# A change to a kernel

A Trainium2 kernel in raw Bass for eight cores. Each change is traced through the code before it is run; then its result is given, and at the end why.

## The reference

~~~python
import math
import jax, jax.numpy as jnp
from jax import lax
import numpy as np
D_MODEL = 1024
BATCH = 32
SEQ = 2048
DEPTH = 1
MIX_WIDTH = D_MODEL
POOL_WIDTH = MIX_WIDTH // 2
POOL_WINDOWS = (2, 4, 8, 16)
POOL_GROUPS = len(POOL_WINDOWS)
POOL_CH = POOL_WIDTH // POOL_GROUPS
SGU_WIDTH = MIX_WIDTH - POOL_WIDTH
SGU_HEADS = 4
SGU_HD = SGU_WIDTH // SGU_HEADS
CHUNK = 128
IN_COLS = POOL_WIDTH + 2 * SGU_WIDTH
D_FF = int(math.ceil((8 * D_MODEL / 3) / 256) * 256)
LN_EPS = 1e-5
DEEPNORM_ALPHA = float((2.0 * DEPTH) ** 0.25)
DEEPNORM_BETA = float((8.0 * DEPTH) ** -0.25)
kernel_name = "hybrid_pool_sgu_deepnorm_layer"
def layer_norm(x, g, b):
    xf = x.astype(jnp.float32)
    mu = jnp.mean(xf, axis=-1, keepdims=True)
    var = jnp.mean(jnp.square(xf - mu), axis=-1, keepdims=True)
    out = (xf - mu) * lax.rsqrt(var + LN_EPS)
    return (out * g.astype(jnp.float32) + b.astype(jnp.float32)).astype(x.dtype)
def causal_multiscale_pool(xp):
    S = xp.shape[1]
    xf = xp.astype(jnp.float32)
    cs0 = jnp.pad(jnp.cumsum(xf, axis=1), ((0, 0), (1, 0), (0, 0)))
    pos = jnp.arange(1, S + 1, dtype=jnp.int32)
    outs = []
    for g, w in enumerate(POOL_WINDOWS):
        sl = slice(g * POOL_CH, (g + 1) * POOL_CH)
        c = cs0[..., sl]
        lower = jnp.pad(c, ((0, 0), (w - 1, 0), (0, 0)))[:, :S]
        cnt = jnp.minimum(pos, w).astype(jnp.float32)[None, :, None]
        outs.append((c[:, 1:] - lower) / cnt - xf[..., sl])
    return jnp.stack(outs, axis=2)
def spatial_gating(z, ln_g, ln_b, w_s, b_s):
    B, S, _ = z.shape
    u, v = z[..., :SGU_WIDTH], z[..., SGU_WIDTH:]
    v = layer_norm(v, ln_g, ln_b)
    v = v.reshape(B, S // CHUNK, CHUNK, SGU_HEADS, SGU_HD)
    mask = jnp.tril(jnp.ones((CHUNK, CHUNK), dtype=w_s.dtype))
    ws = w_s * mask[None]
    mixed = jnp.einsum('hts,bnshd->bnthd', ws, v)
    mixed = mixed + jnp.transpose(b_s)[None, None, :, :, None]
    return u * mixed.reshape(B, S, SGU_WIDTH)
def swiglu_ffn(h, w_gate_up, w_down):
    gu = jnp.einsum('bsd,df->bsf', h, w_gate_up)
    gate, up = gu[..., :D_FF], gu[..., D_FF:]
    return jnp.einsum('bsf,fd->bsd', jax.nn.silu(gate) * up, w_down)
def setup_inputs(seed: int = 0) -> dict:
    key = jax.random.key(seed)
    ks = jax.random.split(key, 16)
    f32 = jnp.float32
    def nrm(k, shape, scale):
        return jax.random.normal(k, shape, f32) * scale
    return {
        "x": jax.random.normal(ks[0], (BATCH, SEQ, D_MODEL), f32),
        "w_in": nrm(ks[1], (DEPTH, D_MODEL, IN_COLS), D_MODEL ** -0.5),
        "pool_w": nrm(ks[2], (DEPTH, POOL_GROUPS, POOL_CH, POOL_CH), POOL_CH ** -0.5),
        "pool_scale": 1.0 + nrm(ks[3], (DEPTH, POOL_WIDTH), 0.1),
        "sgu_ln_g": 1.0 + nrm(ks[4], (DEPTH, SGU_WIDTH), 0.01),
        "sgu_ln_b": nrm(ks[5], (DEPTH, SGU_WIDTH), 0.01),
        "sgu_w": nrm(ks[6], (DEPTH, SGU_HEADS, CHUNK, CHUNK), CHUNK ** -0.5),
        "sgu_b": 1.0 + nrm(ks[7], (DEPTH, SGU_HEADS, CHUNK), 0.01),
        "w_out": nrm(ks[8], (DEPTH, MIX_WIDTH, D_MODEL), MIX_WIDTH ** -0.5 * DEEPNORM_BETA),
        "ln1_g": 1.0 + nrm(ks[9], (DEPTH, D_MODEL), 0.01),
        "ln1_b": nrm(ks[10], (DEPTH, D_MODEL), 0.01),
        "w_gate_up": nrm(ks[11], (DEPTH, D_MODEL, 2 * D_FF), D_MODEL ** -0.5),
        "w_down": nrm(ks[12], (DEPTH, D_FF, D_MODEL), D_FF ** -0.5 * DEEPNORM_BETA),
        "ln2_g": 1.0 + nrm(ks[13], (DEPTH, D_MODEL), 0.01),
        "ln2_b": nrm(ks[14], (DEPTH, D_MODEL), 0.01),
    }
def reference(x, w_in, pool_w, pool_scale, sgu_ln_g, sgu_ln_b, sgu_w, sgu_b,
              w_out, ln1_g, ln1_b, w_gate_up, w_down, ln2_g, ln2_b):
    B, S, _ = x.shape
    alpha = jnp.asarray(DEEPNORM_ALPHA, dtype=x.dtype)
    for l in range(DEPTH):
        proj = jnp.einsum('bsd,dc->bsc', x, w_in[l])
        xp = proj[..., :POOL_WIDTH]
        zg = jax.nn.gelu(proj[..., POOL_WIDTH:], approximate=False)
        pooled = causal_multiscale_pool(xp)
        pool_out = jnp.einsum('bsgc,gcd->bsgd', pooled, pool_w[l].astype(jnp.float32))
        pool_out = (pool_out.reshape(B, S, POOL_WIDTH) * pool_scale[l]).astype(x.dtype)
        sgu_out = spatial_gating(zg, sgu_ln_g[l], sgu_ln_b[l], sgu_w[l], sgu_b[l])
        mix = jnp.concatenate([pool_out, sgu_out], axis=-1)
        mix = jnp.einsum('bsc,cd->bsd', mix, w_out[l])
        h = layer_norm(alpha * x + mix, ln1_g[l], ln1_b[l])
        x = layer_norm(alpha * h + swiglu_ffn(h, w_gate_up[l], w_down[l]), ln2_g[l], ln2_b[l])
    return x
~~~

## The kernel

This version passes the check below. Parts that the changes do not touch are left out, as marked.

~~~python
import numpy as np
from contextlib import ExitStack
import concourse.bass as bass
import concourse.mybir as mybir
from concourse.bass_utils import run_bass_kernel_spmd
F32 = mybir.dt.float32
F16 = mybir.dt.float16
AF = mybir.ActivationFunctionType
ALU = mybir.AluOpType
N_CORES = 8
D = 1024
SEQ = 2048
TOK = 4 * SEQ
T = 1024
NT = TOK // T
DFF = 2816
NJ = DFF // 128
NH = NJ // 2
ALPHA = float(2.0 ** 0.25)
EPS = 1e-5
# ... lines 21 to 23 left out
def span(region, lo, hi):
    return [(region, i) for i in range(lo // GRAN, (hi + GRAN - 1) // GRAN)]
class Sched:
# ... lines 27 to 31 left out
        self.eng, self.fn, self.dur, self.kind, self.nbytes = [], [], [], [], []
        self.deps = []
        self.last_write = {}
        self.reads = {}
# ... lines 36 to 65 left out
    def task(self, eng, fn, reads=(), writes=(), excl=(), dur=0.2):
        return self._add(eng, fn, list(reads) + list(excl), list(writes) + list(excl), dur, "op", 0)
    def dma(self, q, out, in_, reads=(), writes=(), nbytes=524288, is_out=False):
        def fn(e):
            return e.dma_start(out=out, in_=in_)
        t = self._add(q, fn, list(reads), list(writes), 0.1 if q == "sp" else 1.0, "dma", nbytes)
        if is_out:
            self.out_dmas.append(t)
        return t
# ... lines 75 to 78 left out
    def schedule(self):
# ... lines 80 to 90 left out
        due = [0.0] * n
# ... lines 92 to 110 left out
        while count < n:
# ... lines 112 to 144 left out
            for u in users[t]:
                left[u] -= 1
                lat = self.LAT if (self.eng[u] != e or self.kind[t] == "dma") else 0.05
                ready[u] = max(ready[u], fin + lat)
# ... lines 149 to 154 stand in the diff
    def build(self, eng_sems, dma_sems):
        pos = {}
# ... lines 157 to 174 left out
        for e in self.ENGS:
            waited = {}
            prog = []
            for t in self.order[e]:
# ... lines 179 to 188 left out
                if self.kind[t] == "dma" and sem_last[t][1] > 0:
# ... lines 190 to 193 left out
                for k, (sem, val) in best.items():
                    waited[k] = val
                    prog.append(("wait", sem, val))
                prog.append(("op", self.fn[t], pos[t][0], 1 if self.kind[t] == "op" else 16))
            self.prog[e] = prog
        last = {}
        for t in self.out_dmas:
            sem, val = pos[t]
            if id(sem) not in last or last[id(sem)][1] < val:
                last[id(sem)] = (sem, val)
        for sem, val in last.values():
            self.prog["sp"].append(("wait", sem, val))
# ... lines 206 to 211 left out
def build_nc():
    nc = bass.Bass("TRN2", target_bir_lowering=False)
    def din(name, shape):
        return nc.dram_tensor(name, list(shape), F32, kind="ExternalInput").ap()
# ... lines 216 to 225 left out
    w_outp_d = din("w_outp", [128, 4, D])
# ... lines 227 to 233 left out
    w_gu_d = din("w_gate_up", [NJ, 128, 2048])
# ... lines 235 to 237 left out
    out_d = nc.dram_tensor("out", [TOK, D], F32, kind="ExternalOutput").ap()
    scr_gu = nc.dram_tensor("scr_gu", [NJ, 128, 3584], F16, kind="Internal").ap()
    scr_dn = nc.dram_tensor("scr_dn", [7, 128, NH * 512], F16, kind="Internal").ap()
    scr_in = nc.dram_tensor("scr_in", [6, 128, 2048], F16, kind="Internal").ap()
    scr_out = nc.dram_tensor("scr_out", [4, 128, 2048], F16, kind="Internal").ap()
    with ExitStack() as es:
        def sb(name, shape, dt):
            return es.enter_context(nc.sbuf_tensor("sb_" + name, list(shape), dt))
        aR = sb("a", [128, 2 * NJ * 512], F16)
        hT = sb("hT", [128, 7 * 2048], F16)
        H = sb("h", [128, 12, D], F32)
        M = sb("mix", [128, 8, T], F16)
        XS = sb("xs", [128, 8192], F16)
        ring = sb("ring", [128, 7 * 2048], F16)
        g1B = sb("g1B", [128, D], F32)
        b1B = sb("b1B", [128, D], F32)
        g2B = sb("g2B", [128, D], F32)
        b2B = sb("b2B", [128, D], F32)
        Bsg = sb("Bsg", [128, 4, 128], F32)
        wsT = sb("wsT", [128, 4, 128], F16)
        ident = sb("ident", [128, 128], F16)
        g1T = sb("g1T", [128, 8], F32)
        b1T = sb("b1T", [128, 8], F32)
        sgT = sb("sgT", [128, 4], F32)
        scaleT = sb("scaleT", [128, 4], F32)
# ... lines 263 to 269 stand in the diff
        ps = es.enter_context(nc.psum_tensor("ps", [128, 8, 512], F32))
        eng_sems = {e: es.enter_context(nc.semaphore("sem_" + e)) for e in Sched.ENGS}
        dma_sems = {"sp": [es.enter_context(nc.semaphore(f"dsem_sp{i}")) for i in range(24)],
                    "pool": [es.enter_context(nc.semaphore(f"dsem_pool{i}")) for i in range(12)]}
        S = Sched()
        def fv(region, byte_lo, n):
            return region[:, byte_lo // 2: byte_lo // 2 + 2 * n].bitcast(F32)
        def hv(region, byte_lo, n):
            return region[:, byte_lo // 2: byte_lo // 2 + n]
        def bk(b):
            return [("ps", b)]
        def D1(n):
            return 0.15 + n / 960.0
        def D2(n):
            return 0.07 + n / 1920.0
        def A1(n, ptr=0, acc=0):
            return 0.18 + n / 1200.0 + 0.093 * ptr + 0.1 * acc
        def mm(items, bank_i, rd, ncol=512, wr=()):
            def f(t):
                for o, l, r, s0, s1 in items:
                    ins = t.matmul(o, lhsT=l, rhs=r, start=s0, stop=s1, skip_group_check=True)
                return ins
            S.task("pe", f, reads=rd, writes=wr, excl=bk(bank_i), dur=len(items) * (0.216 if ncol == 512 else 0.056))
        def tt(out, in0, in1, op, rd, wr, dur, excl=(), eng="dve"):
            S.task(eng, lambda v: v.tensor_tensor(out=out, in0=in0, in1=in1, op=op),
                   reads=rd, writes=wr, excl=excl, dur=dur)
        def stt(out, in0, scalar, in1, op0, op1, rd, wr, dur, excl=(), accum=None):
            def f(v):
                if accum is None:
                    return v.scalar_tensor_tensor(out=out, in0=in0, scalar=scalar, in1=in1, op0=op0, op1=op1)
                return v.scalar_tensor_tensor(out=out, in0=in0, scalar=scalar, in1=in1, op0=op0, op1=op1,
                                              accum_out=accum)
            S.task("dve", f, reads=rd, writes=wr, excl=excl, dur=dur + (0.1 if accum is not None else 0))
        def ts(out, in0, s1, s2, op0, op1, rd, wr, dur, eng="dve", excl=()):
            S.task(eng, lambda v: v.tensor_scalar(out=out, in0=in0, scalar1=s1, scalar2=s2, op0=op0, op1=op1),
                   reads=rd, writes=wr, dur=dur, excl=excl)
        def act(out, in_, func, rd, wr, dur, excl=(), bias=None, scale=None, accum=None):
            def f(a):
                kw = {}
                if bias is not None:
                    kw["bias"] = bias
                if scale is not None:
                    kw["scale"] = scale
                if accum is not None:
                    kw["accum_out"] = accum
                return a.activation(out=out, in_=in_, func=func, **kw)
            S.task("act", f, reads=rd, writes=wr, excl=excl, dur=dur)
        def load(dst, src, name, q="sp", nbytes=None, rd=()):
            S.dma(q, dst, src, reads=rd, writes=name, nbytes=nbytes or 65536)
        XW = 16384
        KX = [span("xs", 0, XW)]
        def x_keys(half):
            return [("xs", i) for k in range(8)
                    for i in range((k * 2048 + half * 1024) // GRAN, (k * 2048 + half * 1024 + 1024) // GRAN)]
        Xv = XS[:, :].rearrange("p (k t) -> p k t", k=8)
        def load_x(mt):
            if mt >= NT:
# ... lines 327 to 333 stand in the diff
            ring_n[0] += 1
            return s
        def rk(s, lo=0, hi=4096):
            return span("ring", s * 4096 + lo, s * 4096 + hi)
        def rw(s, lo=0, hi=2048):
            return ring[:, s * 2048 + lo: s * 2048 + hi]
        def chunk_load(src, n, key, cast=False):
            s = ring_slot()
            S.dma("pool" if cast else "sp", rw(s, 0, n), src, reads=[] if cast else key if type(key) is list else [key],
                  writes=rk(s, 0, 2 * n), nbytes=256 * n * (2 if cast else 1))
            return s
        def row_slot(mt, b):
            if b >= 4:
                return b
            return b if mt % 2 == 0 else 8 + b
        def hk(s, dh=None):
            if dh is None:
                return span("h", s * 4096, s * 4096 + 4096)
            return span("h", s * 4096 + dh * 2048, s * 4096 + dh * 2048 + 2048)
        def load_rows(mt, b):
            s = row_slot(mt, b)
# ... lines 355 to 368 stand in the diff
            stt(H[:, s, :], H[:, s, :], st[:, row, 5:6], bB[:], ALU.mult, ALU.add,
                hk(s) + [("st", row, 5), bk_], hk(s), 1.28)
        A_HALF = NJ * 1024
        def ak(lo, hi):
# ... lines 373 to 389 stand in the diff
            return span("mix", k * 2048 + lo * 2, k * 2048 + hi * 2)
        HB = {"B11": 0, "B21": 1, "B22": 2, "T1": 3, "T2": 4, "T3": 5, "T4": 6}
# ... lines 392 to 398 left out
        def bank():
            b = bank_i[0] % 8
            bank_i[0] += 1
            return b
# ... lines 403 to 405 left out
        def fetch_in(mt, c):
            if mt == 0:
                in_chunks[c] = chunk_load(w_in_d[c], 2048, None, cast=True)
            elif mt == 1:
                s = in_chunks[c]
                S.dma("sp", scr_in[c], rw(s), reads=rk(s, 0, 4096) + [("ev", 0, 20 + 2 * c)], writes=[("scr_in", c)])
                return s
# ... lines 413 to 418 stand in the diff
            load(scaleT[:], scaleT_d, ["scaleT"], nbytes=2048)
            load(cw[:], cw_d, ["cw"], nbytes=32768)
            load(g1T[:], g1T_d, ["g1T"], nbytes=4096)
            load(b1T[:], b1T_d, ["b1T"], nbytes=4096)
            load(fv(hT, 0, 512).rearrange("p (h t) -> p h t", h=4), sguwT_d, span("hT", 0, 2048), nbytes=262144)
            load(fv(hT, 2048, 512).rearrange("p (h t) -> p h t", h=4), maskT_d, span("hT", 2048, 4096), nbytes=262144)
# ... lines 425 to 431 stand in the diff
            tt(wsT[:].rearrange("p h t -> p (h t)"), fv(hT, 0, 512), fv(hT, 2048, 512), ALU.mult,
               span("hT", 0, 4096), ["wsT"], D1(512))
# ... lines 434 to 437 left out
        def setup_late():
            load(g1B[:], g1B_d, ["g1B"], nbytes=524288, rd=[("ev", 1, 1)])
            load(b1B[:], b1B_d, ["b1B"], nbytes=524288, rd=[("ev", 1, 1)])
# ... lines 441 to 447 stand in the diff
        def setup_pe():
            b = bank()
            mm([(ps[:, b, h * 128:(h + 1) * 128], hv(hT, 4096, 512)[:, h * 128:(h + 1) * 128], wsT[:, h, :], True, True)
# ... lines 451 to 464 stand in the diff
            def vmm(b, sl):
                bi = bank()
# ... lines 467 to 494 stand in the diff
                mv = M[:, 4 + h, half * 512:half * 512 + 512]
                mkk = mk(4 + h, half * 512, half * 512 + 512)
                uo = U_O + h * 2048 + half * 1024
                stt(mv.rearrange("p (q t) -> p q t", q=4), ps[:, bi, :].rearrange("p (q t) -> p q t", q=4),
                    sgT[:, h:h + 1], Bsg[:, h:h + 1, :].broadcast_to([128, 4, 128]), ALU.mult, ALU.add,
                    ["Bsg", "sgT"], mkk, D1(512), excl=bk(bi))
                tt(mv, mv, uv[:, h, half * 512:half * 512 + 512], ALU.mult, mkk + ak(uo, uo + 1024), mkk, D2(512))
            sl = [fetch_in(mt, 0), fetch_in(mt, 1)]
            for b in range(8):
                vmm(b, sl)
# ... lines 505 to 523 stand in the diff
                for half in range(2):
                    bi = cmm(g, half, s)
                    act(xp[:, g, 16 + half * 512:16 + half * 512 + 512], ps[:, bi, :], AF.Copy, [],
                        xpk(g, 16 + half * 512, 16 + half * 512 + 512), A1(512), excl=bk(bi))
                if odd:
                    S.task("pool", lambda e, g=g: e.tensor_copy(out=xp[:, g, 0:16], in_=halo[:, g, :]),
                           reads=[("halo", g)], writes=xpk(g, 0, 16), dur=0.3)
# ... lines 531 to 537 left out
                S.task("dve", lambda v, g=g, w=w, init=init: v.tensor_tensor_scan(
                    out=yv, data0=xp[:, g, 16:1040], data1=xp[:, g, 16 - w:1040 - w], initial=init,
                    op0=ALU.add, op1=ALU.subtract),
                    reads=xpk(g, 0, 1040) + ([("ylast", g)] if odd else []), writes=yk, dur=2.2)
                if not odd:
                    S.task("dve", lambda v, g=g: v.tensor_copy(out=ylast[:, g:g + 1], in_=yv[:, T - 1:T]),
                           reads=yk, writes=[("ylast", g)], dur=0.1)
# ... lines 545 to 562 stand in the diff
            if half == 1:
                for a, b in ((0, 2), (2, 4)):
                    d = D2(1024)
# ... lines 566 to 573 left out
        def out_stage(mt):
# ... lines 575 to 595 left out
            if mt == 0:
                for i in range(4):
                    v = (fold_v, Hs_v)[i % 2](i // 2)
# ... lines 599 to 645 stand in the diff
                w = ring[:, gw(s, blk): gw(s, blk) + 512].rearrange("p (k f) -> p k f", k=4)
                h = hTv(bn_).rearrange("p (k t) -> p k t", k=4)
                mm([(ps[:, bi, :], w[:, k, :], h[:, k, :], first and k == 0, k == 3) for k in range(4)], bi,
# ... lines 649 to 651 left out
            def P(name, j):
# ... lines 653 to 678 left out
                elif name == 3:
                    prod(j, 6, "B22", xb, False)
                    act(l2, ps[:, xb, :], AF.Silu, [], sk(l2o, 1024), A1(512), excl=bk(xb))
                    tt(a2, a2, l2, ALU.mult, a2k + sk(l2o, 1024), a2k, D2(512))
                elif name == 4:
# ... lines 684 to 696 stand in the diff
            def o(x):
                return x + f0 * 1024
            tt(hv(dreg, o(dst_o), n), hv(aR, o(a_o[1]), n) if a_o[0] == "a" else hv(hT, o(a_o[1]), n), hv(aR, o(b_o), n),
               op, span(a_o[0], o(a_o[1]), o(a_o[1]) + 2 * n) + ak(o(b_o), o(b_o) + 2 * n),
               span(dname, o(dst_o), o(dst_o) + 2 * n), D2(n))
        A11, A12, A21, A22 = a_off(0, 0), a_off(0, NH), a_off(1, 0), a_off(1, NH)
        E1 = 12288
        KSPLIT = ((0, 2), (2, 4), (4, 6), (6, 8), (8, 10), (10, 11))
        XB = (5, 6, 7, 4)
        YB = (0, 1, 2, 3)
        def dn_row_stt(b, mt, dh, bi, first, final):
            s = row_slot(mt, b)
            row = 16 + b
            hh = H[:, s, dh * 512:(dh + 1) * 512]
# ... lines 711 to 780 stand in the diff
            for dh in range(2):
                for k0, k1 in ((0, 2), (2, 4), (4, 6), (6, 8), (8, 10), (10, 11)):
# ... lines 783 to 789 left out
                    for b in range(8):
                        bi = banks[b]
                        items, rd = [], []
                        for k, x in fs:
                            f = k + NH * (x if dh == 0 else 1 - x)
                            o = a_off(b // 4, f) + (b % 4) * 256
# ... lines 796 to 807 stand in the diff
                reg = H[:, s0:s0 + 2, :].rearrange("p a c -> p (a c)").bitcast(F16)
                base = s0 * 4096
# ... lines 810 to 820 left out
                for p_, i in ((0, 0), (1, 1), (2, 2), (5, 3), (3, 4), (4, 5), (6, 6)):
                    S.dma("sp", scr_dn[p_, :, k * 512:(k + 1) * 512], v(i), reads=kk(i),
                          writes=[("scr_dnp", p_, k)], nbytes=131072)
        def drain(g):
# ... lines 825 to 838 stand in the diff
            drain(dn)
            if mt + 1 < NT:
# ... lines 841 to 850 stand in the diff
                    dn_prep(0)
        S.schedule()
        S.build(eng_sems, dma_sems)
# ... lines 854 to 886 left out
def kernel(x, w_in, pool_w, pool_scale, sgu_ln_g, sgu_ln_b, sgu_w, sgu_b,
# ... lines 888 to 894 left out
    wu = wi[:, :, 512:1024].reshape(8, 128, 2, 256).transpose(2, 1, 0, 3).reshape(2, 128, 2048)
    wp = wi[:, :, 0:512].reshape(8, 128, 2, 256).transpose(2, 1, 0, 3).reshape(2, 128, 2048)
# ... lines 897 to 903 stand in the diff
        "w_in": f(np.concatenate([wv, wu, wp], axis=0)),
        "pool_wT": f(f(pool_w)[0].transpose(2, 0, 1)),
        "scaleT": f(f(pool_scale)[0].reshape(4, 128).T),
# ... lines 907 to 923 left out
        in_maps.append(dict(shared, x=xc, xT=xT))
# ... lines 925 to 929 left out
~~~

## The check

Each version is built for the chip and then run in the instruction-level simulator with its race detector on. The run must end, and the outputs must be finite and agree with the reference within bounds. A version can fail by a data race, a semaphore race, a deadlock, NaN or inf, wrong values, a read of memory that it has not written, or a refusal by the build. The simulator fills memory that was never written with NaN and refuses most reads of bytes that still belong to an earlier tile.

## Change 1, to the kernel above

~~~diff
--- before.py
+++ after.py
@@ -149,6 +149,7 @@
                 if left[u] == 0 and self.eng[u] != "pe":
                     avail[self.eng[u]].add(u)
         self.order = order
+        self.due = due
         self.done = done
         self.makespan = max(done)
         self.ideal_end = clock
@@ -263,7 +264,7 @@
         cw = sb("cw", [128, 4, 16], F32)
         halo = sb("halo", [128, 4, 16], F16)
         ylast = sb("ylast", [128, 4], F32)
-        nhalf = sb("nhalf", [128, 1], F32)
+        nhalf = sb("nhalf", [128, 8], F32)
         st = sb("st", [128, 24, 8], F32)
         stv = sb("stv", [128, 8, 12], F32)
         junk = sb("junk", [128, D], F16)
@@ -327,7 +328,7 @@
                 return
             for half in range(2):
                 S.dma("pool", Xv[:, :, half * 512:(half + 1) * 512], xT_d[mt, :, :, half * 512:(half + 1) * 512],
-                      writes=x_keys(half), nbytes=2 << 20)
+                      reads=[("evd", mt - 2, 2 + 2 * half)], writes=x_keys(half), nbytes=2 << 20)
         ring_n = [1]
         def ring_slot():
             s = ring_n[0] % NRING
@@ -355,14 +356,22 @@
             r0 = mt * T + b * 128
             S.dma("sp", H[:, s, :], x_d[r0:r0 + 128, :], reads=[("ev", 0, 8 + b)] if mt == 0 else [],
                   writes=hk(s), nbytes=524288)
-        def ln_stats(row, s, out16, out16_keys):
-            nm, ssq, ve, rs = (st[:, row, c:c + 1] for c in (2, 3, 4, 5))
+        def ln_square(row, s):
+            nm, ssq = st[:, row, 2:3], st[:, row, 3:4]
             ts(nm, st[:, row, 0:1], st[:, row, 1:2], -1.0 / D, ALU.add, ALU.mult,
                [("st", row, 0), ("st", row, 1)], [("st", row, 2)], 0.12)
-            act(out16, H[:, s, :], AF.Square, hk(s) + [("st", row, 2)], out16_keys + [("st", row, 3)],
-                A1(D, 1, 1), bias=nm, accum=ssq)
-            ts(ve, ssq, 1.0 / D, EPS, ALU.mult, ALU.add, [("st", row, 3)], [("st", row, 4)], 0.3, eng="pool")
-            tt(rs, ve, nhalf[:, 0:1], ALU.pow, [("st", row, 4), "nhalf"], [("st", row, 5)], 0.8, eng="pool")
+            act(junk[:], H[:, s, :], AF.Square, hk(s) + [("st", row, 2)], ["junk", ("st", row, 3)],
+                A1(D, 1, 1) + 0.1, bias=nm, accum=ssq)
+        def ln_rstd(r0, n, z):
+            def col(c):
+                return st[:, r0:r0 + n, c:c + 1]
+            def ck(c):
+                return [("st", r, c) for r in range(r0, r0 + n)]
+            ts(col(4), col(3), 1.0 / D, EPS, ALU.mult, ALU.add, ck(3), ck(4), 0.5, eng="pool")
+            tt(col(5), col(4), nhalf[:, 0:n].rearrange("p (n o) -> p n o", o=1), ALU.pow, ck(4) + ["nhalf"], ck(5), 0.95,
+               eng="pool")
+            if z:
+                tt(col(6), col(2), col(5), ALU.mult, ck(2) + ck(5), ck(6), 0.5, eng="pool")
         def ln_affine(row, s, gB, bB, gk, bk_):
             stt(H[:, s, :], H[:, s, :], st[:, row, 2:3], gB[:], ALU.add, ALU.mult,
                 hk(s) + [("st", row, 2), gk], hk(s), 1.27)
@@ -373,17 +382,18 @@
             return span("a", lo, hi)
         def a_off(half, f):
             return half * A_HALF + f * 1024
-        XP_O, XP_W = 14208, 1040
-        Y_O = 10112
+        XP_O, XP_W = 12288, 1280
+        Y_O = 8192
         U_O = A_HALF + 14336
         Z_O = A_HALF + 6144
-        Z16_O = 0
-        GV_O = A_HALF
         xp = hv(aR, XP_O, 4 * XP_W).rearrange("p (g t) -> p g t", g=4)
         yv = fv(aR, Y_O, T)
         uv = hv(aR, U_O, 4 * T).rearrange("p (h t) -> p h t", h=4)
         zv = hv(aR, Z_O, 8 * 512).rearrange("p (b c) -> p b c", b=8)
-        z16 = hv(aR, Z16_O, 4 * D).rearrange("p (b c) -> p b c", b=4)
+        z16_at = [("a", i * 2048) for i in range(4)] + [("hT", 24576), ("hT", 26624), ("a", A_HALF), ("a", A_HALF + 2048)]
+        def z16(b):
+            r, o = z16_at[b]
+            return hv(aR if r == "a" else hT, o, D), span(r, o, o + 2048)
         def xpk(g, lo, hi):
             return ak(XP_O + g * XP_W * 2 + lo * 2, XP_O + g * XP_W * 2 + hi * 2)
         def mk(k, lo, hi):
@@ -413,6 +423,8 @@
             else:
                 return chunk_load(scr_in[c], 2048, ("scr_in", c))
             return in_chunks[c]
+        def woutp():
+            return H[:, 10:12, :].rearrange("p a c -> p (a c)").bitcast(F16)
         def setup_early():
             load(ident[:], ident_d, ["ident"], q="pool")
             load(sgT[:], sgT_d, ["sgT"], nbytes=2048)
@@ -425,7 +437,7 @@
             load(hv(hT, 4096, 512), sbB_d, span("hT", 4096, 5120), q="pool", nbytes=262144)
             load(fv(hT, 5120, 512).rearrange("p (h t) -> p h t", h=4), bsB_d, span("hT", 5120, 7168), nbytes=262144)
             load(fv(hT, 7168, 512).rearrange("p (g c) -> p g c", g=4), poolwT_d, span("hT", 7168, 9216), nbytes=262144)
-            load(hv(hT, 10240, 4096).rearrange("p (g c) -> p g c", g=4), w_outp_d, span("hT", 10240, 18432), q="pool",
+            load(woutp().rearrange("p (g c) -> p g c", g=4), w_outp_d, hk(10) + hk(11), q="pool",
                  nbytes=2 << 20)
             Hs = H[:, 8:10, :].rearrange("p a c -> p (a c)").bitcast(F16).rearrange("p (d h c) -> p d h c", d=2, h=4)
             load(Hs, w_outs_d, hk(8) + hk(9), q="pool", nbytes=2 << 20)
@@ -441,7 +453,7 @@
             load(g2B[:], g2B_d, ["g2B"], nbytes=524288, rd=[("ev", 1, 1)])
             load(b2B[:], b2B_d, ["b2B"], nbytes=524288, rd=[("ev", 1, 1)])
         def fold_v(dh):
-            return hv(hT, 18432 + dh * 4096, 2048), span("hT", 18432 + dh * 4096, 22528 + dh * 4096)
+            return hv(hT, 20480 + dh * 4096, 2048), span("hT", 20480 + dh * 4096, 24576 + dh * 4096)
         def Hs_v(dh):
             v = H[:, 8:10, :].rearrange("p a c -> p (a c)").bitcast(F16)
             return v[:, dh * 2048:(dh + 1) * 2048], span("h", 8 * 4096 + dh * 4096, 8 * 4096 + dh * 4096 + 4096)
@@ -451,14 +463,14 @@
                 for h in range(4)], b, span("hT", 4096, 5120) + ["wsT"], 128)
             tt(Bsg[:].rearrange("p h t -> p (h t)"), ps[:, b, :], fv(hT, 5120, 512), ALU.add,
                span("hT", 5120, 7168), ["Bsg"], D1(512), excl=bk(b))
-            fold = hv(hT, 18432, 4096).rearrange("p (d g c) -> p d g c", d=2, g=4)
+            fold = hv(hT, 20480, 4096).rearrange("p (d g c) -> p d g c", d=2, g=4)
             for dh in range(2):
                 for g in range(4):
                     b = bank()
                     mm([(ps[:, b, :], hv(hT, 9216, 512)[:, g * 128:(g + 1) * 128],
-                         hv(hT, 10240, 4096)[:, g * 1024 + dh * 512: g * 1024 + dh * 512 + 512], True, True)], b,
-                       span("hT", 9216, 18432))
-                    o = 18432 + dh * 4096 + g * 1024
+                         woutp()[:, g * 1024 + dh * 512: g * 1024 + dh * 512 + 512], True, True)], b,
+                       span("hT", 9216, 10240) + hk(10) + hk(11))
+                    o = 20480 + dh * 4096 + g * 1024
                     act(fold[:, dh, g, :], ps[:, b, :], AF.Copy, [], span("hT", o, o + 1024), A1(512), excl=bk(b))
         def in_stage(mt, prev):
             odd = mt % 2
@@ -467,28 +479,35 @@
                 mm([(ps[:, bi, :], Xv[:, k, b * 128:(b + 1) * 128],
                      rw(sl[k // 4], (k % 4) * 512, (k % 4) * 512 + 512), k == 0, k == 7) for k in range(8)], bi,
                    x_keys(b // 4) + rk(sl[0], 0, 4096) + rk(sl[1], 0, 4096), wr=[("ev", mt, b)])
-                go = GV_O + (b % 2) * 2048
-                gv = fv(aR, go, 512)
-                act(gv, ps[:, bi, :], AF.Gelu, [], ak(go, go + 2048), A1(512), excl=bk(bi))
-                S.task("dve", lambda v: v.bn_stats(out=stv[:, b, 0:6], in_=gv), reads=ak(go, go + 2048),
+                go = 12288 + (b % 4) * 2048
+                gv = fv(hT, go, 512)
+                gk = span("hT", go, go + 2048)
+                act(gv, ps[:, bi, :], AF.Gelu, [], gk, A1(512), excl=bk(bi))
+                S.task("dve", lambda v: v.bn_stats(out=stv[:, b, 0:6], in_=gv), reads=gk,
                        writes=[("stv", b, 0)], dur=D1(512))
                 S.task("dve", lambda v: v.bn_aggr(out=stv[:, b, 6:8], in_=stv[:, b, 0:6]), reads=[("stv", b, 0)],
                        writes=[("stv", b, 1)], dur=0.2)
-                ts(stv[:, b, 8:9], stv[:, b, 7:8], 1.0, EPS, ALU.mult, ALU.add, [("stv", b, 1)], [("stv", b, 2)], 0.3,
-                   eng="pool")
-                tt(stv[:, b, 9:10], stv[:, b, 8:9], nhalf[:, 0:1], ALU.pow, [("stv", b, 2), "nhalf"],
-                   [("stv", b, 3)], 0.8, eng="pool")
-                zo = Z_O + b * 1024
-                ts(zv[:, b, :], gv, stv[:, b, 6:7], stv[:, b, 9:10], ALU.subtract, ALU.mult,
-                   ak(go, go + 2048) + [("stv", b, 1), ("stv", b, 3)], ak(zo, zo + 1024), D2(512))
+                if b % 2 == 1:
+                    p0 = b - 1
+                    def col(c):
+                        return stv[:, p0:p0 + 2, c:c + 1]
+                    def ck(c):
+                        return [("stv", p0, c), ("stv", p0 + 1, c)]
+                    ts(col(8), col(7), 1.0, EPS, ALU.mult, ALU.add, ck(1), ck(2), 0.5, eng="pool")
+                    tt(col(9), col(8), nhalf[:, 0:2].rearrange("p (n o) -> p n o", o=1), ALU.pow, ck(2) + ["nhalf"],
+                       ck(3), 0.95, eng="pool")
+                    for x in (p0, b):
+                        go = 12288 + (x % 4) * 2048
+                        zo = Z_O + x * 1024
+                        ts(zv[:, x, :], fv(hT, go, 512), stv[:, x, 6:7], stv[:, x, 9:10], ALU.subtract, ALU.mult,
+                           span("hT", go, go + 2048) + [("stv", x, 1), ("stv", x, 3)], ak(zo, zo + 1024), 0.42)
             def cmm(c, half, s):
                 bi = bank()
                 w = rw(s).rearrange("p (k c) -> p k c", k=8)
                 mm([(ps[:, bi, :], w[:, k, (c % 2) * 128:(c % 2) * 128 + 128], Xv[:, k, half * 512:half * 512 + 512],
                      k == 0, k == 7) for k in range(8)], bi, x_keys(half) + rk(s, 0, 4096), wr=[("ev", mt, 8 + 2 * (c % 4) + half)] if c < 4 else ())
                 return bi
-            def sgu(h, half):
-                bi = bank()
+            def sgu(h, half, bi):
                 mm([(ps[:, bi, q * 128:(q + 1) * 128], zv[:, half * 4 + q, h * 128:(h + 1) * 128], wsT[:, h, :],
                      True, True) for q in range(4)], bi,
                    ak(Z_O + half * 4096, Z_O + half * 4096 + 4096) + ["wsT"], 128)
@@ -505,19 +524,7 @@
             if mt == 0:
                 setup_pe()
             if prev is not None:
-                ln1_z(prev, 0)
-                transposes(prev, 0)
-                ln1_z(prev, 1)
-            for c in range(4):
-                if c % 2 == 0:
-                    s = fetch_in(mt, 2 + c // 2)
-                for half in range(2):
-                    bi = cmm(c, half, s)
-                    uo = U_O + c * 2048 + half * 1024
-                    act(uv[:, c, half * 512:half * 512 + 512], ps[:, bi, :], AF.Gelu, [], ak(uo, uo + 1024), A1(512),
-                        excl=bk(bi))
-            if prev is not None:
-                transposes(prev, 1)
+                ln1_z(prev)
             for g in range(4):
                 if g % 2 == 0:
                     s = fetch_in(mt, 4 + g // 2)
@@ -545,18 +552,29 @@
                     tt(yv[:, 0:16], yv[:, 0:16], cw[:, g, :], ALU.mult, yk + ["cw"], yk, 0.12)
                 stt(M[:, g, :], xp[:, g, 16:1040], -float(w), yv, ALU.mult, ALU.add, yk + xpk(g, 16, 1040),
                     mk(g, 0, T), D1(T))
-            for half in range(2):
-                for h in range(4):
-                    sgu(h, half)
+            if prev is not None:
+                transposes(prev, 0)
+            for c in range(4):
+                if c == 3 and prev is not None:
+                    transposes(prev, 1)
+                if c % 2 == 0:
+                    s = fetch_in(mt, 2 + c // 2)
+                for half in range(2):
+                    bi = cmm(c, half, s)
+                    uo = U_O + c * 2048 + half * 1024
+                    act(uv[:, c, half * 512:half * 512 + 512], ps[:, bi, :], AF.Gelu, [], ak(uo, uo + 1024), A1(512),
+                        excl=bk(bi))
+            return [lambda b, h=h, half=half: sgu(h, half, b) for half in range(2) for h in range(4)]
         def transposes(mt, half):
-            for k in range(8):
+            for k in (0, 4, 1, 5, 2, 6, 3, 7):
                 bi = bank()
                 pv = ps[:, bi, :].bitcast(F16)
-                def f(t, k=k, pv=pv):
+                zs = [z16(half * 4 + q) for q in range(4)]
+                def f(t, k=k, pv=pv, zs=zs):
                     for q in range(4):
-                        ins = t.transpose(pv[:, q * 128:(q + 1) * 128], z16[:, q, k * 128:(k + 1) * 128], ident[:])
+                        ins = t.transpose(pv[:, q * 128:(q + 1) * 128], zs[q][0][:, k * 128:(k + 1) * 128], ident[:])
                     return ins
-                S.task("pe", f, reads=ak(Z16_O, Z16_O + 8192) + ["ident"], excl=bk(bi), dur=4 * 0.056)
+                S.task("pe", f, reads=[x for z in zs for x in z[1]] + ["ident"], excl=bk(bi), dur=4 * 0.056)
                 n = ("B11", "T3")[half] if k < 4 else ("B21", "B22")[half]
                 act(hTv(n, k % 4, k % 4 + 1), pv[:, 0:512], AF.Identity, ["g1T", "b1T"], hTk(n, k % 4, k % 4 + 1),
                     A1(512, 2), excl=bk(bi), scale=g1T[:, k:k + 1], bias=b1T[:, k:k + 1])
@@ -599,47 +617,54 @@
                     S.dma("sp", scr_out[i], v[0], reads=v[1] + [("ev", 0, 16 + i)], writes=[("scr_out", i)])
             ln1_stats(mt)
         def ln1_stats(mt):
+            for half in range(2):
+                for b in range(half * 4, half * 4 + 4):
+                    ln_square((mt % 2) * 8 + b, row_slot(mt, b))
+                ln_rstd((mt % 2) * 8 + half * 4, 4, True)
+        def ln1_z(mt):
             for b in range(8):
-                row = (mt % 2) * 8 + b
-                ln_stats(row, row_slot(mt, b), junk[:], ["junk"])
-                tt(st[:, row, 6:7], st[:, row, 2:3], st[:, row, 5:6], ALU.mult, [("st", row, 2), ("st", row, 5)],
-                   [("st", row, 6)], 0.3, eng="pool")
-        def ln1_z(mt, half):
-            for b in range(half * 4, half * 4 + 4):
                 s = row_slot(mt, b)
                 row = (mt % 2) * 8 + b
-                zo = Z16_O + (b % 4) * 2048
-                act(z16[:, b % 4, :], H[:, s, :], AF.Identity, hk(s) + [("st", row, 5), ("st", row, 6)],
-                    ak(zo, zo + 2048), A1(D, 2), scale=st[:, row, 5:6], bias=st[:, row, 6:7])
+                z, zk = z16(b)
+                act(z, H[:, s, :], AF.Identity, hk(s) + [("st", row, 5), ("st", row, 6)], zk,
+                    A1(D, 2), scale=st[:, row, 5:6], bias=st[:, row, 6:7])
         def ln1_affines(mt):
             for b in range(8):
                 ln_affine((mt % 2) * 8 + b, row_slot(mt, b), g1B, b1B, "g1B", "b1B")
         S1O, S2O, S4O, SL1O, SL2O = 0, 4096, 8192, 12288, 14336
-        def gu_products(mt):
+        def gu_products(mt, sgus):
             info = {}
             def gw(s, i):
                 return s * 3584 + i * 512
             def start(j):
                 s = j % 4
-                if mt == 0:
-                    blk = [ring[:, gw(s, i): gw(s, i) + 512] for i in range(7)]
-                    def bkk(i, n=1):
-                        return span("ring", 2 * gw(s, i), 2 * gw(s, i) + n * 1024)
-                    for i, c in ((0, 0), (4, 1024)):
-                        S.dma("pool", ring[:, gw(s, i): gw(s, i) + 1024], w_gu_d[j, :, c:c + 1024],
-                              writes=bkk(i, 2), nbytes=1 << 19)
-                    d = D2(512)
-                    tt(blk[3], blk[4], blk[5], ALU.add, bkk(4) + bkk(5), bkk(3), d)
-                    tt(blk[4], blk[0], blk[4], ALU.subtract, bkk(0) + bkk(4), bkk(4), d)
-                    tt(blk[2], blk[3], blk[0], ALU.subtract, bkk(3) + bkk(0), bkk(2), d)
-                    tt(blk[6], blk[1], blk[2], ALU.subtract, bkk(1) + bkk(2), bkk(6), d)
-                    S.dma("sp", scr_gu[j], ring[:, gw(s, 0): gw(s, 0) + 3584], reads=bkk(0, 7),
-                          writes=[("scr_gu", j)], nbytes=917504)
+                def bkk(i, n=1):
+                    return span("ring", 2 * gw(s, i), 2 * gw(s, i) + n * 1024)
+                def bl(i, n=1):
+                    return ring[:, gw(s, i): gw(s, i) + n * 512]
+                def gk(*ii):
+                    return [("scr_gu", j, i) for i in ii]
+                if mt <= 1:
+                    for i, c in ((0, 0), (5, 1024)):
+                        if mt == 0:
+                            S.dma("pool", bl(i, 2), w_gu_d[j, :, c:c + 1024], writes=bkk(i, 2), nbytes=1 << 19)
+                            S.dma("sp", scr_gu[j, :, i * 512:(i + 2) * 512], bl(i, 2), reads=bkk(i, 2),
+                                  writes=gk(i, i + 1), nbytes=1 << 18)
+                        else:
+                            S.dma("sp", bl(i, 2), scr_gu[j, :, i * 512:(i + 2) * 512], reads=gk(i, i + 1),
+                                  writes=bkk(i, 2), nbytes=1 << 18)
+                    d = 0.42
+                    tt(bl(3), bl(6), bl(5), ALU.add, bkk(5, 2), bkk(3), d)
+                    tt(bl(4), bl(0), bl(6), ALU.subtract, bkk(0) + bkk(6), bkk(4), d)
+                    tt(bl(2), bl(3), bl(0), ALU.subtract, bkk(3) + bkk(0), bkk(2), d)
+                    tt(bl(6), bl(1), bl(2), ALU.subtract, bkk(1, 2), bkk(6), d)
+                    if mt == 1:
+                        S.dma("sp", scr_gu[j, :, 1024:2560], bl(2, 3), reads=bkk(2, 3), writes=gk(2, 3, 4), nbytes=393216)
+                        S.dma("sp", scr_gu[j, :, 3072:3584], bl(6), reads=bkk(6), writes=gk(6), nbytes=131072)
                 else:
                     for i, n in ((0, 3), (3, 4)):
-                        S.dma("sp", ring[:, gw(s, i): gw(s, i) + n * 512], scr_gu[j, :, i * 512:(i + n) * 512],
-                              reads=[("scr_gu", j)], writes=span("ring", 2 * gw(s, i), 2 * gw(s, i) + n * 1024),
-                              nbytes=n * 131072)
+                        S.dma("sp", bl(i, n), scr_gu[j, :, i * 512:(i + n) * 512], reads=gk(*range(i, i + n)),
+                              writes=bkk(i, n), nbytes=n * 131072)
                 info[j] = s
             def prod(j, blk, bn_, bi, first):
                 s = info[j]
@@ -684,13 +709,19 @@
                     prod(j, 5, "T4", yb, False)
                     tt(a1, ps[:, yb, :], s2, ALU.add, sk(s2o, 2048), a1k, D1(512), excl=bk(yb))
                     tt(a1, a1, l1, ALU.mult, a1k + sk(l1o, 1024), a1k, D2(512))
-            for c in range(NJ + 1):
+            head = ((1, 0), (2, 0), (1, 1), (2, 1), (6, 0), (6, 1), (5, 0), (7, 0), (1, 2), (3, 0), (4, 0), (2, 2),
+                    (5, 1), (7, 1), (6, 2), (3, 1), (4, 1))
+            for name, j in head:
+                P(name, j)
+            for c in range(3, NJ + 1):
                 for name, dj in ((1, 0), (5, 1), (2, 0), (7, 1), (6, 0), (3, 1), (4, 1)):
                     j = c - dj
                     if 0 <= j < NJ:
                         P(name, j)
                         if c == NJ:
                             yield
+                    if name in (2, 3) and sgus:
+                        sgus.pop(0)(5 + len(sgus) % 3)
         def asum(dst_o, dst_r, a_o, b_o, op, f0, f1):
             n = (f1 - f0) * 512
             dreg, dname = dst_r
@@ -711,70 +742,77 @@
             stt(hh, hh, ALPHA if first else 1.0, ps[:, bi, :], ALU.mult, ALU.add, hk(s, dh),
                 hk(s, dh) + ([("st", row, dh)] if final else []), D1(512), excl=bk(bi),
                 accum=st[:, row, dh:dh + 1] if final else None)
-        def ln2(mt, b):
-            s = row_slot(mt, b)
-            row = 16 + b
-            ln_stats(row, s, junk[:], ["junk"])
-            ln_affine(row, s, g2B, b2B, "g2B", "b2B")
-            r0 = mt * T + b * 128
-            S.dma("sp", out_d[r0:r0 + 128, :], H[:, s, :], reads=hk(s), nbytes=524288, is_out=True)
+        def ln2(mt, bs, batch):
+            for b in bs:
+                ln_square(16 + b, row_slot(mt, b))
+            for b in range(bs[0], bs[-1] + 1, batch):
+                ln_rstd(16 + b, batch, False)
+            for b in bs:
+                s = row_slot(mt, b)
+                ln_affine(16 + b, s, g2B, b2B, "g2B", "b2B")
+                r0 = mt * T + b * 128
+                S.dma("sp", out_d[r0:r0 + 128, :], H[:, s, :], reads=hk(s), nbytes=524288, is_out=True)
         def dn_strassen(mt):
             ring_n[0] = 4
+            seen = []
             def phase(prod, reg, base, banks, first):
                 regv, regn = reg
-                for c, (k0, k1) in enumerate(((0, 4), (4, 8), (8, 11))):
-                    s = chunk_load(scr_dn[prod, :, k0 * 512:k1 * 512], (k1 - k0) * 512,
-                                   [("scr_dnp", prod, k) for k in range(k0, k1)])
-                    for i in range(4):
-                        bi = banks[i]
-                        mm([(ps[:, bi, :], hv(regv, base + k * 1024 + i * 256, 128),
-                             rw(s, (k - k0) * 512, (k - k0 + 1) * 512), first and k == 0, k == NH - 1)
-                            for k in range(k0, k1)], bi,
-                           [x for k in range(k0, k1) for x in span(regn, base + k * 1024 + i * 256,
-                                                                   base + k * 1024 + i * 256 + 256)]
-                           + rk(s, 0, (k1 - k0) * 1024))
-                        yield c, i
-            for c, i in phase(0, (aR, "a"), A11, XB, True):
-                if c == 2:
+                ss = [chunk_load(scr_dn[prod, :, k0 * 512:k1 * 512], (k1 - k0) * 512,
+                                 [("scr_dnp", prod, k) for k in range(k0, k1)]) for k0, k1 in ((0, 4), (4, 8), (8, 11))]
+                parts = [(k0, k1, i) for k0, k1 in ((0, 4), (4, 8), (8, 11)) for i in range(4)] if prod == 0 \
+                    else [(0, NH, i) for i in range(4)]
+                for k0, k1, i in parts:
+                    bi = banks[i]
+                    mm([(ps[:, bi, :], hv(regv, base + k * 1024 + i * 256, 128),
+                         rw(ss[k // 4], (k % 4) * 512, (k % 4 + 1) * 512), first and k == 0, k == NH - 1)
+                        for k in range(k0, k1)], bi,
+                       [x for k in range(k0, k1)
+                        for x in span(regn, base + k * 1024 + i * 256, base + k * 1024 + i * 256 + 256)]
+                       + [x for c in range(k0 // 4, (k1 + 3) // 4) for x in rk(ss[c])],
+                       wr=[("evd", mt, len(seen))] if i == 0 and k0 == 0 else ())
+                    yield i, k1 == NH
+                seen.append(prod)
+            summed = False
+            for i, last in phase(0, (aR, "a"), A11, XB, True):
+                if last:
                     dn_row_stt(i, mt, 0, XB[i], True, False)
                 yield
-                if c == 0 and i == 3:
+                if i == 3 and not last and not summed:
+                    summed = True
                     for f0, f1 in KSPLIT:
                         asum(E1, (hT, "hT"), ("a", A21), A22, ALU.add, f0, f1)
                     for f0, f1 in KSPLIT:
                         asum(A21, (aR, "a"), ("a", A11), A21, ALU.subtract, f0, f1)
             for f0, f1 in KSPLIT:
                 asum(A11, (aR, "a"), ("hT", E1), A11, ALU.subtract, f0, f1)
-            for c, i in phase(1, (aR, "a"), A12, YB, True):
-                if c == 2:
+            for i, last in phase(1, (aR, "a"), A12, YB, True):
+                if last:
                     dn_row_stt(i, mt, 0, YB[i], False, True)
                 yield
             for f0, f1 in KSPLIT:
                 asum(A12, (aR, "a"), ("a", A12), A11, ALU.subtract, f0, f1)
-            for c, i in phase(4, (aR, "a"), A11, XB, False):
-                if c == 2:
+            for i, last in phase(4, (aR, "a"), A11, XB, False):
+                if last:
                     dn_row_stt(4 + i, mt, 0, XB[i], True, False)
                 yield
-            for c, i in phase(5, (aR, "a"), A21, YB, True):
-                if c == 2:
+            for i, last in phase(5, (aR, "a"), A21, YB, True):
+                if last:
                     dn_row_stt(4 + i, mt, 1, YB[i], True, False)
                 yield
-            for c, i in phase(3, (hT, "hT"), E1, XB, False):
-                if c == 2:
+            for i, last in phase(3, (hT, "hT"), E1, XB, False):
+                if last:
                     dn_row_stt(4 + i, mt, 1, XB[i], False, True)
                 yield
-            for c, i in phase(6, (aR, "a"), A22, YB, False):
-                if c == 2:
+            for i, last in phase(6, (aR, "a"), A22, YB, False):
+                if last:
                     dn_row_stt(4 + i, mt, 0, YB[i], False, True)
                 yield
-            for i in range(4):
-                ln2(mt, 4 + i)
-            for c, i in phase(2, (aR, "a"), A12, XB, False):
-                if c == 2:
+            ln2(mt, range(4, 8), 4)
+            for i, last in phase(2, (aR, "a"), A12, XB, False):
+                if last:
                     dn_row_stt(i, mt, 1, XB[i], True, True)
                 yield
-            for i in range(4):
-                ln2(mt, i)
+            ln2(mt, range(4), 1 if mt == NT - 1 else 4)
         def dn_plain(mt):
             ring_n[0] = 4
             banks = (5, 6, 7, 4, 0, 1, 2, 3)
@@ -796,12 +834,12 @@
                             items.append((ps[:, bi, :], hv(aR, o, 128), rv[:, k - k0, x, :], k == 0 and x == 0,
                                           k == NH - 1 and x == 1))
                             rd += ak(o, o + 256)
-                        mm(items, bi, rd + rk(s, 0, 2 * n))
+                        mm(items, bi, rd + rk(s, 0, 2 * n), wr=[("evd", mt, (dh * 6 + k0 // 2) // 2)] if b == 0 else ())
                         if k1 == NH:
                             dn_row_stt(b, mt, dh, bi, True, True)
                         yield
-            for b in (4, 5, 6, 7, 0, 1, 2, 3):
-                ln2(mt, b)
+            ln2(mt, range(4, 8), 4)
+            ln2(mt, range(4), 4)
         def dn_prep(spare):
             for k in range(NH):
                 s0 = spare * 4 + (k % 2) * 2
@@ -825,14 +863,15 @@
             for _ in g:
                 pass
         setup_early()
-        in_stage(0, None)
+        for i, f in enumerate(in_stage(0, None)):
+            f(bank())
         out_stage(0)
         load_x(1)
-        in_stage(1, 0)
+        sgus = in_stage(1, 0)
         setup_late()
         ln1_affines(0)
         for mt in range(NT):
-            gu = gu_products(mt)
+            gu = gu_products(mt, sgus)
             dn = dn_plain(mt) if mt == 0 else dn_strassen(mt)
             for _ in gu:
                 next(dn)
@@ -841,10 +880,10 @@
                 out_stage(mt + 1)
                 if mt + 2 < NT:
                     load_x(mt + 2)
-                    in_stage(mt + 2, mt + 1)
+                    sgus = in_stage(mt + 2, mt + 1)
                 else:
+                    ln1_z(mt + 1)
                     for half in range(2):
-                        ln1_z(mt + 1, half)
                         transposes(mt + 1, half)
                 ln1_affines(mt + 1)
                 if mt == 0:
@@ -897,7 +936,7 @@
     wo = f(w_out)[0]
     wg = f(w_gate_up)[0].reshape(2, 4, 128, 2, NJ, 128)
     wg = wg.transpose(4, 2, 3, 0, 1, 5)
-    wg = np.stack([wg[:, :, 0, 0], wg[:, :, 0, 1], wg[:, :, 1, 0], wg[:, :, 1, 1]], axis=2)
+    wg = np.stack([wg[:, :, 0, 0], wg[:, :, 0, 1], wg[:, :, 1, 1], wg[:, :, 1, 0]], axis=2)
     wd = f(w_down)[0].reshape(2, NH, 128, 2, 512).transpose(1, 2, 0, 3, 4)
     wd = np.stack([wd[:, :, 0, 0], wd[:, :, 1, 0], wd[:, :, 1, 1], wd[:, :, 0, 1]], axis=2)
     shared = {
~~~

### Trace

1. Hunks in order:
- `self.due` is kept.
- `nhalf` goes from 1 to 8 columns.
- `load_x` gains an `evd` read.
- `ln_stats` is split into `ln_square` and a batched `ln_rstd`.
- `XP_O`, `XP_W` and `Y_O` move; z16 gets eight places in `aR` and `hT`.
- `w_outp` moves to H slots 10 and 11; fold moves to hT 20480.
- gv moves to hT 12288, four slots, with statistics in pairs.
- `sgu` takes its bank; in_stage does pool before u and returns the sgu closures.
- Transposes take k as 0,4,1,5,...
- gu gets new block places, a two-step `scr_gu`, a `head` list and sgus on banks 5 to 7.
- dn phases load three chunks at once, ln2 is batched, `wg` blocks 2 and 3 swap, and the main loop passes `sgus`.

2. Bytes of `aR`. The size is 2*22*512*2 = 45056 and `A_HALF` = 22528.
- z16 0..3 take 0..8192, y takes 8192..12288, xp takes 12288 + 4*1280*2 = 22528.
- z16 6 and 7 take 22528..26624, zv takes 28672..36864, uv takes 36864..45056.

No two overlap, and xp ends exactly at the half. The highest xp column touched is 1040 of 1280.

3. Bytes of `hT`, 28672 in all. gv takes 12288..20480 (T1, T2). z16 4 and 5 take 24576..28672 (T4). Half 0 of the transposes writes B11 and B21; half 1 writes B22 (8192) and T3 (20480..24576). Is T4 overwritten while half 1 still reads z16 there? The transposes write no T4, and the block under `if half == 1:` sits after the k loop, so anything it puts in T4 follows all eight reads in program order, and each read lists `z[1]`. Closed.

4. Setup. Fold is at 20480..28672, and `fold_v` and `setup_pe` both say so. `woutp()` views H slots 10 and 11 as 4096 fp16. The load writes `hk(10) + hk(11)` and the matmul reads those keys. Hs keeps slots 8 and 9. Odd row loads into 8..11 carry `hk(s)`. gv for tile 0 ends at 20480, clear of fold.

5. Paired statistics. At b=1, p0=0: `col(7)` of rows 0 and 1 reads keys `("stv", 0, 1)` and `("stv", 1, 1)`, both written by bn_aggr. The pool engine writes key 2, then key 3, which z reads. b=4 reuses gv slot 0, and its writer names the same span that z(0) read. The lambdas use `gv`, which is not rebound when `go` is. At b=7 the slots are 2 and 3. Everything is SBUF, as GpSimd needs.

6. `ln_rstd`. ln1 rows are 0..3, 4..7, 8..11, 12..15; ln2 rows are 20..23 and 16..19, below 24. Shapes are [128,n,1] on both inputs, with n at most 4. The write of `nhalf` is in lines left out, so whether it fills all columns is not printed. For the last tile, batch 1 gives `range(0, 4, 1)`, four single rows. Column 6 is formed only for ln1, the only reader of it.

7. Deferred sgu. The list is half 0 h 0..3, then half 1. Loop c=3 pops two (after names 2 and 3), c=4 two, c=5 two, c=6 the last two. Could gu(mt) overwrite zv or uv first? zv half 0 is f = 6..9 of the upper half, zv half 1 is f = 10..13, uv is f = 14..21. Half 0 is popped by c=4. At c=6 the newest j is 6, below 10. Taking the activations of j to go to f=j, as dn reads them, no sgu follows a write of its input. M rows 4..7 are then complete before `out_stage(mt + 1)`, and the previous out_stage is already emitted. For tile 0 the closures run at once with `bank()`.

8. sgu banks. The pop happens before the argument is evaluated: lengths 7,6,5,4,3,2,1,0 give banks 6,5,7,6,5,7,6,5. The bank choice of `P` is in lines left out. Printed evidence: at c=NJ, dn's first three matmul groups go to 5, 6 and 7 while P(7), P(3), P(4) of j=21 are still to come, and bank 4 follows P(4). That fits gu on banks 0..4.

9. `head` order. Each j still runs 1,2,6,5,7,3,4, and j=2 has 1,2,6 done before c=3, where 5,7,3,4 follow. (1,2) stands before (3,0) and (4,0), where the old loop had two j open. Would j=2 reuse an accumulator of j=0? Name 3 ends xb with `prod(j, 6, "B22", xb, False)` and Silu of xb alone, so xb carries an earlier sum. Three xb banks would be needed if name 1 opens it. The Trainium skill's PSUM page says a first matmul clears the bits and overwrites, so reuse would give wrong numbers. The definition is left out. Five banks fit three xb and two more. (2,2) is placed after (4,0), which protects l1 of that parity. Not shown to fail.

10. Weight blocks. New stack order is 00, 01, 11, 10. `bl(0,2)` holds 00 and 01, `bl(5,2)` holds 11 and 10. Old: 3 = 10+11, 4 = 00-10, 2 = 3-00, 6 = 01-2. New: 3 = bl6+bl5, 4 = bl0-bl6, 2 = bl3-bl0, 6 = bl1-bl2. These are identical, and bl6 is overwritten only after both its readers and the scratch store, which reads `bkk(i, 2)`.

11. `scr_gu`. Tile 0 writes keys 0,1,5,6 (raw). Tile 1 reads them, then writes 2,3,4 (columns 1024..2560) and 6 (3072..3584). Tile 2 on reads 0..2 and 3..6, all written. The store of 6 follows the load of 5 and 6 through key 6. The skill's DMA page requires a completion wait between such DMAs, and the keys carry that dependency to the scheduler.

12. dn chunks. `ring_n` = 4, so the first phase loads slots 4,5,6, bytes 16384..28672, during c=NJ. j=21 is in gu slot 1, bytes 7168..14336: no overlap, and keys cover j=22's absence. k=8..10 use `ss[2]`, offsets 0..2. Full phases run k 0..10 with `first and k == 0`. `summed` fires once, after i=3 of the first chunk and after gu's four yields. A11 is rewritten only after phase 0.

13. `evd`. dn_plain writes indices 0..5, dn_strassen 0..6. `load_x` reads 2 and 4 of mt-2, emitted after dn(mt-2). For mt=1 the key is never written, so it adds no wait. No cycle arises.

14. in_stage order. Pool fetches 4 and 5 before 2 and 3. Tile 1 uses the slots stored by chunk index, so order does not matter. `sgus` is empty by the last gu. The final branch runs `ln1_z` over eight disjoint places, then both transposes.

15. No fault is established. The riskiest access is (1,2) before (3,0), which rests on unprinted bank choice but fits the five-bank layout. The deferred read of zv is closed by the last pop at c=6 against f=10. The forecast is a pass, with the remaining doubt on those unprinted banks and the `nhalf` fill.

Verdict before the run: it passes the check (chance of passing: 84 in 100).

### Result

The version passed the check. It also gave the right result on a Trainium2 chip.

## Why change 1 passed

A near version produced NaN or inf:

~~~text
NonfiniteError: sb_hT has 1065 nan elements, 1.62506103515625%
~~~

From that version to this one (the hunks that bear on the fault; 2 others are left out):

~~~diff
--- before.py
+++ after.py
@@ -424,4 +424,6 @@
                 return chunk_load(scr_in[c], 2048, ("scr_in", c))
             return in_chunks[c]
+        def woutp():
+            return H[:, 10:12, :].rearrange("p a c -> p (a c)").bitcast(F16)
         def setup_early():
             load(ident[:], ident_d, ["ident"], q="pool")
@@ -436,5 +438,5 @@
             load(fv(hT, 5120, 512).rearrange("p (h t) -> p h t", h=4), bsB_d, span("hT", 5120, 7168), nbytes=262144)
             load(fv(hT, 7168, 512).rearrange("p (g c) -> p g c", g=4), poolwT_d, span("hT", 7168, 9216), nbytes=262144)
-            load(hv(hT, 10240, 4096).rearrange("p (g c) -> p g c", g=4), w_outp_d, span("hT", 10240, 18432), q="pool",
+            load(woutp().rearrange("p (g c) -> p g c", g=4), w_outp_d, hk(10) + hk(11), q="pool",
                  nbytes=2 << 20)
             Hs = H[:, 8:10, :].rearrange("p a c -> p (a c)").bitcast(F16).rearrange("p (d h c) -> p d h c", d=2, h=4)
@@ -462,12 +464,12 @@
             tt(Bsg[:].rearrange("p h t -> p (h t)"), ps[:, b, :], fv(hT, 5120, 512), ALU.add,
                span("hT", 5120, 7168), ["Bsg"], D1(512), excl=bk(b))
-            fold = hv(hT, 18432, 4096).rearrange("p (d g c) -> p d g c", d=2, g=4)
+            fold = hv(hT, 20480, 4096).rearrange("p (d g c) -> p d g c", d=2, g=4)
             for dh in range(2):
                 for g in range(4):
                     b = bank()
                     mm([(ps[:, b, :], hv(hT, 9216, 512)[:, g * 128:(g + 1) * 128],
-                         hv(hT, 10240, 4096)[:, g * 1024 + dh * 512: g * 1024 + dh * 512 + 512], True, True)], b,
-                       span("hT", 9216, 18432))
-                    o = 18432 + dh * 4096 + g * 1024
+                         woutp()[:, g * 1024 + dh * 512: g * 1024 + dh * 512 + 512], True, True)], b,
+                       span("hT", 9216, 10240) + hk(10) + hk(11))
+                    o = 20480 + dh * 4096 + g * 1024
                     act(fold[:, dh, g, :], ps[:, b, :], AF.Copy, [], span("hT", o, o + 1024), A1(512), excl=bk(b))
         def in_stage(mt, prev):
~~~

The easiest place to break is the order inside `in_stage(0, None)`. All eight `vmm(b, sl)` calls come before `setup_pe()`. The change puts gelu output in hT at `go = 12288 + (b % 4) * 2048`, bytes 12288 to 20480, so nothing that `setup_pe` reads may lie there. The line that keeps this right is the load into `woutp()` with `hk(10) + hk(11)`. The other hT inputs of `setup_pe` end at byte 10240.

The near version still loaded `w_outp_d` into hT bytes 10240 to 18432. Groups 1 to 3 (from 12288) were overwritten with fp32 gelu values, then read as fp16 weights. The keys ordered the accesses, so this was overwritten content and no race.

The message fits: 1065 is 1.62506% of 65536, which is 128 x 512, one `mm` operand. Random low halves of fp32 words give fp16 NaN in 2046 of 65536 patterns, about 1.56% over all elements. 1065 is not a multiple of 128, as NaN columns in a fold output would give. The likely first read is g=1, dh=0, at byte 12288.

The rule comes from the code: a dependency key orders accesses but does not preserve a value. Before this change gv lay in `aR` at `GV_O = A_HALF`, which protected the old hT placement.

The trace in hindsight. Step 4 came nearest the risk: it named the new H place, the matching keys and "gv for tile 0 ends at 20480, clear of fold". It did not say that `vmm` precedes `setup_pe`, or that gv would have destroyed `w_outp` at its old hT place, so the reason for the move was missed. Step 15 ranked the `head` order as riskiest instead, and called the deferred zv read closed.

Steps 8 and 9 rested on the bank choice of `P` in left-out lines, step 7 on where gu writes its products, and step 6 on the unprinted `nhalf` fill. The pass in the simulator and on the chip settles these for this version. The two hunks left out of the diff above are not isolated by the near version's run.

To carry over. When a scratch buffer moves into a region that also stages setup data, list each staged operand's bytes and check that they lie clear of the scratch or that its last read is emitted before the first scratch write there, since keys only preserve the emitted order.
